# A change to a kernel

A Trainium2 kernel in raw Bass. Each change is traced through the code before it is run; then its result is given, and at the end why.

## The inputs

From the reference program:

~~~python
D_MODEL = 1024
BATCH = 1
SEQ = 512
DEPTH = 2
N_MIXERS = 2
N_MLA_LAYERS = (DEPTH + N_MIXERS - 1) // N_MIXERS
N_RNN_LAYERS = DEPTH // N_MIXERS
N_HEADS = 16
Q_LORA = 384
KV_LORA = 256
QK_NOPE = 64
QK_ROPE = 32
QK_HEAD = QK_NOPE + QK_ROPE
V_HEAD = 64
ROPE_THETA = 10000.0
Q_BLOCK = 128
D_RNN = D_MODEL
RNN_BLOCKS = 4
RNN_BW = D_RNN // RNN_BLOCKS
CONV_W = 4
LRU_C = 8.0
N_EXPERTS = 32
N_GROUPS = 8
EXPERTS_PER_GROUP = N_EXPERTS // N_GROUPS
TOP_K = 2
D_EXPERT = 512
MOE_BLOCK = 128
EPS = 1e-6
kernel_name = "hybrid_mla_rglru_grouped_moe_adaln"
~~~

The reference program's inputs, by name, type and shape:

~~~text
x: float32 [1, 512, 1024]
c: float32 [1, 1024]
positions: int32 [1, 512]
norm_mix: float32 [2, 1024]
norm_ffn: float32 [2, 1024]
w_ada: float32 [2, 1024, 6144]
b_ada: float32 [2, 6144]
mla_w_in: float32 [1, 1024, 672]
mla_q_a_norm: float32 [1, 384]
mla_kv_a_norm: float32 [1, 256]
mla_w_q_b: float32 [1, 384, 1536]
mla_w_kv_b: float32 [1, 256, 2048]
mla_q_norm: float32 [1, 96]
mla_k_norm: float32 [1, 96]
mla_w_o: float32 [1, 1024, 1024]
rnn_w_in: float32 [1, 1024, 2048]
rnn_conv_w: float32 [1, 4, 1024]
rnn_conv_b: float32 [1, 1024]
rnn_lam_f: float32 [1, 1024]
rnn_w_rf: float32 [1, 4, 256, 256]
rnn_b_rf: float32 [1, 1024]
rnn_w_if: float32 [1, 4, 256, 256]
rnn_b_if: float32 [1, 1024]
rnn_lam_b: float32 [1, 1024]
rnn_w_rb: float32 [1, 4, 256, 256]
rnn_b_rb: float32 [1, 1024]
rnn_w_ib: float32 [1, 4, 256, 256]
rnn_b_ib: float32 [1, 1024]
rnn_w_o: float32 [1, 1024, 1024]
w_router: float32 [1024, 32]
router_bias: float32 [32]
moe_w_gu: float32 [2, 32, 1024, 1024]
moe_w_dn: float32 [2, 32, 512, 1024]
~~~

## The kernel

This version passes the check below. Parts that the changes do not touch are left out, as marked.

~~~python
from contextlib import ExitStack
import numpy as np
import concourse.bass as bass
from concourse import mybir
P = 128
F32 = mybir.dt.float32
I32 = mybir.dt.int32
ALU = mybir.AluOpType
ACT = mybir.ActivationFunctionType
AX = mybir.AxisListType
D = 1024
SEQ = 512
KT = D // P
TT = SEQ // P
HALF = 512
# ... lines 16 to 20 left out
NE, NG, EPG = 32, 8, 4
# ... lines 22 to 36 left out
ROWS = 32
TILES = P // ROWS
# ... lines 39 to 69 left out
VROW = {}
# ... lines 71 to 75 left out
    VCOUNT[_name] = _rows
    _n += _rows
# ... lines 78 to 86 stand in the diff
    _stage(f"lat{_i}", "AD")
    if _i == TT - 1:
        _stage("ffncols0", "DD")
    if _i:
        _stage(f"latT{_i - 1}", "AD")
_stage("q0", "AAA")
_stage(f"latT{TT - 1}", "AD")
for _i in range(1, TT):
    _stage(f"q{_i}", "AAA")
# ... lines 96 to 107 stand in the diff
_stage("xb0", "DD")
for _b in range(NBLK):
    _stage(f"gate_r{_b}", "AA")
# ... lines 111 to 121 stand in the diff
def trunk(nc, x, c, positions, norm_mix, norm_ffn, w_ada, b_ada, mla_w_in, mla_q_a_norm, mla_kv_a_norm,
          mla_w_q_b, mla_w_kv_b, mla_q_norm, mla_k_norm, mla_w_o, rnn_w_in, rnn_conv_w, rnn_conv_b,
# ... lines 124 to 126 left out
    with ctx:
        def sb(name, shape, dt=F32):
            return ctx.enter_context(nc.sbuf_tensor(name, shape, dt))
        def sem(name):
            return ctx.enter_context(nc.semaphore(name))
        ps = ctx.enter_context(nc.psum_tensor("ps", [P, 8, HALF], F32))
# ... lines 133 to 138 left out
        arena = sb("arena", [P, 18944])
        x_tok = sb("x_tok", [P, TT, D])
        gate_bc = sb("gate_bc", [P, 2, D])
        ident = sb("ident", [P, P])
        ones = sb("ones", [P, P])
        before = sb("before", [P, P])
# ... lines 145 to 156 left out
        scale_col = sb("scale_col", [P, 4, KT])
        shift_col = sb("shift_col", [P, 4, KT])
        ss = sb("ss", [P, TT])
        std = sb("std", [P, TT])
        rstd = sb("rstd", [P, TT])
        eps = sb("eps", [P, 1])
        ropeg = sb("ropeg", [P, 2, ROPE])
        pos_i = sb("pos_i", [P, TT], I32)
        router_w = sb("router_w", [P, KT, NE])
# ... lines 166 to 190 left out
        def view(t, off, *dims):
            n = 1
            for d in dims:
                n *= d
            v = t[:, off:off + n]
            if len(dims) == 2:
                v = v.rearrange("p (a b) -> p a b", a=dims[0])
            elif len(dims) == 3:
                v = v.rearrange("p (a b c) -> p a b c", a=dims[0], b=dims[1])
            assert len(dims) < 4
            return v
        hT = view(arena, 0, KT, SEQ)
# ... lines 203 to 223 left out
        mla_small = sb("mla_small", [P, 576])
# ... lines 225 to 241 left out
        q_gain = view(mla_small, 568, 1)
        q_flat = view(arena, 0, TT * H * QK)
        kv_flat = view(arena, 6144, TT * H * (NOPE + VH))
# ... lines 245 to 250 stand in the diff
        xn_rnn = view(arena, 10240, TT, D)
        pad = SEQ + 3
        xb_pad = view(arena, 10240, 2, pad)
        xc_ = [view(ring_gu0, n * 2 * SEQ, 2, SEQ) for n in range(2)]
        gate_ = [view(ring_gu0, (2 + n) * 2 * SEQ, 2, SEQ) for n in range(2)]
        gtmp = view(arena, 13320, 2, SEQ)
        r_s = view(arena, 14344, 4, SEQ)
# ... lines 258 to 261 left out
        scores = view(arena, 16384, TT, NE)
# ... lines 263 to 281 left out
        xn_moe = view(arena, 12288, TT, D)
# ... lines 283 to 291 left out
        S = {}
        for name in (
                "x_in", "c_in", "rows_in", "misc_in", "brow_in", "pool_const", "mrow_set", "mrow_in", "c_ready", "ada_in0", "ada_in1",
                "ada_in2", "ada_in3", "cols_made", "ffn_in", "more_pe", "more_pool",
                "ada_used", "unit", "a_free", "d_free", "dve_order", "act_order", "pool_order", "pool_step", "cols_set",
                "mod_ready", "resid_ready", "ss_ready", "rstd_ready", "xn_ready", "w_in_in", "w_qb_in", "w_kvb_in",
# ... lines 298 to 304 stand in the diff
                "stage_in2", "stage_used", "acc1_zero", "acc1_bias", "y_in0", "y_in1", "y_in2", "y_in3", "ov_done", "out_done",
# ... lines 306 to 308 left out
        OV = [{n: ctx.enter_context(nc.semaphore(f"more{l}_{n}")) for n in (
            "w_in", "idx", "gathered", "xT_made", "xT_ready", "gu_done", "sil", "hmid", "hmidT",
# ... lines 311 to 317 stand in the diff
            return not (isinstance(value, int) and value <= 0)
        def emptied(g):
            who, n = evacuated(g)
            return S["a_free" if who == "A" else "d_free"], n
        def last_of(name, count):
            return {OWNER[g]: g for g in range(STAGES[name], STAGES[name] + count)}.values()
        def mine(name, count, who):
            return [(n, STAGES[name] + n) for n in range(count) if OWNER[STAGES[name] + n] == who]
        def in_order(eng, name):
            n = [0]
            def then(ins):
                n[0] += 1
                ins.then_inc(S[name], 1)
                eng.wait_ge(S[name], n[0])
# ... lines 332 to 359 left out
        def _(sp):
            def load_ada(n):
                ch, hf = divmod(n, 2)
# ... lines 363 to 369 left out
            sp.dma_start(x_tok[:, :, :], x[0].rearrange("(i p) d -> p i d", p=P)).then_inc(S["x_in"], 16)
# ... lines 371 to 394 left out
            for l in range(2):
                if l == 0:
# ... lines 397 to 399 left out
                    for r in range(2 * KT):
                        for j in range(3):
                            if r:
                                sp.wait_ge(S["stage_used"], 3 * (r - 1) + j + 1)
# ... lines 404 to 410 stand in the diff
                    sp.dma_start(xn_dram.rearrange("(i p) d -> p i d", p=P), xn_moe).then_inc(S["xn_saved"], 16)
                    sp.dma_start(DN[1].rearrange("p k n -> p (k n)"), dn_rows(l, 1)).then_inc(S["dn_in1"], 16)
                    sp.wait_ge(S["unit"], STAGES["ada1g"] + 4)
                    sp.dma_start(GU[1].rearrange("p k n -> p (k n)"), gu_rows(l, 1)).then_inc(S["gu_in1"], 16)
                else:
                    sp.dma_start(w_o, rnn_w_o[0].rearrange("(k p) n -> p k n", p=P)).then_inc(S["w_o_in"], 16)
                    for b in range(1, NBLK):
# ... lines 418 to 421 left out
                        sp.wait_ge(S["unit"], STAGES[f"rg{b - 1}"] + 8)
# ... lines 423 to 429 stand in the diff
                    sp.dma_start(xn_dram.rearrange("(i p) d -> p i d", p=P), xn_moe).then_inc(S["xn_saved"], 16)
# ... lines 431 to 440 left out
                sp.wait_ge(S["order_ready"], l + 1)
# ... lines 442 to 472 left out
        def _(pool):
# ... lines 474 to 502 left out
            g.memset(eps[:, :], EPS).then_inc(S["pool_const"], 1)
# ... lines 504 to 531 left out
            for l in range(2):
                if l == 1:
                    for b in range(NBLK):
                        gate_s = gate_[b % 2]
                        pool.wait_ge(S["a_free"], evacuated(STAGES[f"gate_r{b}"] + 1)[1])
                        then(g.tensor_tensor(gtmp, gate_s, gate_s, ALU.mult))
                        then(g.tensor_scalar(gtmp, gtmp, 0.044715, 1.0, ALU.mult, ALU.add))
                        g.tensor_tensor(gtmp, gtmp, gate_s, ALU.mult).then_inc(S["gz_ready"], 1)
                        pool.wait_ge(S["gs_ready"], b + 1)
# ... lines 541 to 547 stand in the diff
                def gather(t):
                    if t >= 2:
                        pool.wait_ge(S["xT_made"], NU * l + t - 1)
                    for q in range(TILES):
                        col = column(*BLOCKS[TILES * t + q])
                        part = slice(q * ROWS, (q + 1) * ROWS)
                        g.indirect_dma_start(xg[part, t % 2, :], None, xn_dram,
                                             bass.IndirectOffsetOnAxis(ap=tok_idx[0:ROWS, col:col + 1], axis=0),
                                             bounds_check=SEQ - 1, oob_is_err=False).then_inc(S[f"gathered{t % 2}"], 16)
# ... lines 557 to 575 left out
                with pool.Fori(0, MAX_EXTRA) as u:
                    with pool.If(n_more > u):
# ... lines 578 to 581 left out
                        g.indirect_dma_start(xg[0:ROWS, MORE_SET, :], None, xn_dram,
                                             bass.IndirectOffsetOnAxis(ap=idx_in[0:ROWS, :], axis=0),
                                             bounds_check=SEQ - 1, oob_is_err=False).then_inc(o["gathered"], 16)
# ... lines 585 to 601 left out
        def _(pe):
            mm, tr = nc.tensor.matmul, nc.tensor.transpose
# ... lines 604 to 608 left out
            tr(bank(g)[:, 0:NVROW], vrows[:, :], ident[0:NVROW, 0:NVROW]).then_inc(S["unit"], 1)
            tr(bank(g + 1)[:, 0:48], brows[:, :], ident[0:48, 0:48]).then_inc(S["unit"], 1)
            tr(bank(g + 2)[:, 0:7], mrows[:, :], ident[0:7, 0:7]).then_inc(S["unit"], 1)
# ... lines 612 to 616 left out
            def sum_rows(g, acc, r, hf):
                half = acc[:, hf * HALF:(hf + 1) * HALF]
                if r is None:
                    return mm(bank(g), ones[:, :], half, start=True, stop=True)
                mm(bank(g), ones[:, :], half, start=True, stop=False)
                return mm(bank(g), pick[:, r, :], gate_bias[:, hf * HALF:(hf + 1) * HALF], start=False, stop=True)
            def norm_transposes(u, ks=range(KT)):
# ... lines 624 to 646 stand in the diff
            sum_columns(2, gate_bc[:, 0, :], 0, 0)
            norm_transposes(0, range(KT - 1))
            pe.wait_ge(S["ada_used"], 4)
            sum_columns(2, gate_bc[:, 1, :], KT, 0).then_inc(S["cols_made"], 1)
            pe.wait_ge(S["mod_ready"], 1)
            norm_transposes(0, range(KT - 1, KT))
            pe.wait_ge(S["w_in_in"], 16)
# ... lines 654 to 660 stand in the diff
                        last = mm(bank(g)[:, 0:width], hT[:, k, i * P:(i + 1) * P],
                                  w_in[:, k, hf * HALF:hf * HALF + width], start=(k == 0), stop=(k == KT - 1))
                    last.then_inc(S["unit"], 1)
            def lat_transposes(i):
                for last_unit in last_of(f"lat{i}", 2):
# ... lines 666 to 672 stand in the diff
            def q_tile(i):
# ... lines 674 to 680 stand in the diff
                    last.then_inc(S["unit"], 1)
            lat_tile(0)
# ... lines 683 to 685 left out
            lat_transposes(1)
# ... lines 687 to 693 stand in the diff
            pe.wait_ge(S["w_qb_in"], 16)
# ... lines 695 to 699 left out
            pe.wait_ge(*emptied(STAGES[f"latT{TT - 1}"] + 1))
# ... lines 701 to 715 stand in the diff
                pe.wait_ge(*emptied(last_unit))
            for last_unit in last_of("gate0", 4):
                pe.wait_ge(*emptied(last_unit))
# ... lines 719 to 777 left out
                head_step(H // 2, p, tail=True)
# ... lines 779 to 786 stand in the diff
            pe.wait_ge(S["w_o_in"], 16)
            for last_unit in last_of("oT", 8):
                pe.wait_ge(*emptied(last_unit))
# ... lines 790 to 796 stand in the diff
            pe.wait_ge(S["stage_used"], 3 * KT)
            columns1("ada1a", (0, 1), 2)
            for l in range(2):
                if l == 1:
                    norm_transposes(2)
                    for last_unit in last_of("norm2", 8):
                        pe.wait_ge(*emptied(last_unit))
                    def channels(name, b, w, w_sem):
# ... lines 805 to 812 stand in the diff
                            last.then_inc(S["unit"], 1)
                    channels("xb", 0, w_xb, "wx_in")
                    for b in range(NBLK):
# ... lines 816 to 819 left out
                        pe.wait_ge(S["xc_ready"], b + 1)
# ... lines 821 to 828 stand in the diff
                            last.then_inc(S["unit"], 1)
# ... lines 830 to 832 left out
                    for ks in (range(ready), range(ready, KT)):
                        if ks[0]:
# ... lines 835 to 867 stand in the diff
                for i in range(TT):
                    for j in range(i + 1):
                        last = mm(bank(g + 1)[:, i * NE:(i + 1) * NE], (before if j == i else ones)[:, :],
# ... lines 871 to 882 stand in the diff
                              stop=(n == 2 * TT - 1))
                last.then_inc(S["unit"], 1)
                pe.wait_ge(S["hot_wt_ready"], l + 1)
                for n in range(2 * TT):
# ... lines 887 to 895 stand in the diff
                for last_unit in last_of(f"slots{l}", 2):
                    pe.wait_ge(*emptied(last_unit))
                if l == 0:
                    for last_unit in last_of("ada1b", 1):
                        pe.wait_ge(*emptied(last_unit))
                    for last_unit in last_of("ada1g", 4):
                        pe.wait_ge(*emptied(last_unit))
                base = NB * l
                def rows_transposed(t):
                    pe.wait_ge(S[f"gathered{t % 2}"], ((NU - t % 2 + 1) // 2 * l + t // 2 + 1) * 16 * TILES)
# ... lines 906 to 980 left out
        def _(act):
# ... lines 982 to 1008 left out
            def rms_stats(u):
                xn = NORM_XN[u]
                for i in range(TT):
                    if u == 0:
                        act.wait_ge(S["x_in"], 16)
                    else:
                        act.wait_ge(S["resid_ready"], 4 * (u - 1) + i + 1)
                    last = A(xn[:, i, :], x_tok[:, i, :], ACT.Square, accum_out=ss[:, i:i + 1])
                then(last)
                A(std[:, :], ss[:, :], ACT.Sqrt, bias=eps[:, :], scale=1.0 / D).then_inc(S["ss_ready"], 1)
            def modulated(u):
                act.wait_ge(S["mod_ready"], u + 1)
                for k, g in mine(f"norm{u}", KT, "A"):
                    act.wait_ge(S["unit"], g + 1)
                    A(hT[:, k, :], bank(g), ACT.Identity, scale=scale_col[:, u, k:k + 1],
                      bias=shift_col[:, u, k:k + 1]).then_inc(S["a_free"], 1)
# ... lines 1025 to 1075 left out
            for n in range(4):
                for i in range(TT):
                    g = STAGES["kv"] + 4 * n + i
                    act.wait_ge(S["unit"], g + 1)
                    A(kv_tok[:, i, 4 * n:4 * n + 4, :].rearrange("p h d -> p (h d)"), bank(g), ACT.Copy,
                      scale=lat_r[:, 1, i:i + 1]).then_inc(S["a_free"], 1)
# ... lines 1082 to 1093 left out
            def head_step(it, p, last_pair=False, tail=False):
                s = it * 8 + p
                if not tail:
# ... lines 1097 to 1099 left out
                    A(probs[:, p % 2, :], ps[:, 2 + p % 4, :], ACT.Exp, bias=nmax[:, p % 4:p % 4 + 1],
                      accum_out=rsum[:, p // 4, p % 4:p % 4 + 1]).then_inc(S["p_ready"], 1)
# ... lines 1102 to 1119 left out
            for k, g in mine("oT", 8, "A"):
                act.wait_ge(S["unit"], g + 1)
                A(oT[:, k, :], bank(g), ACT.Copy).then_inc(S["a_free"], 1)
            def columns1(name, u):
                g = STAGES[name]
                act.wait_ge(S["unit"], g + 1)
                A(shift_col[:, u, :], bank(g)[:, 0:KT], ACT.Copy)
                A(scale_col[:, u, :], bank(g)[:, KT:2 * KT], ACT.Copy).then_inc(S["a_free"], 1)
            for l in range(2):
                if l == 1:
                    rms_stats(2)
                    modulated(2)
                    for b in range(NBLK):
                        if counts(b - 1):
                            act.wait_ge(S["y_ready"], b - 1)
                        for m, g in mine(f"gate_r{b}", 2, "A"):
                            act.wait_ge(S["unit"], g + 1)
                            A(gate_[b % 2][:, m, :], bank(g), ACT.Copy).then_inc(S["a_free"], 1)
                        act.wait_ge(S["gz_ready"], b + 1)
                        A(gtmp, gtmp, ACT.Sigmoid, scale=GELU_SCALE).then_inc(S["gs_ready"], 1)
                        if counts(b):
                            act.wait_ge(S["y_ready"], b)
                        for n in range(8):
# ... lines 1143 to 1148 left out
                            last.then_inc(S["a_free"], 1)
                        act.wait_ge(S["a_free"], evacuated(STAGES[f"rg{b}"] + 7)[1])
                        for dr in range(2):
                            for m in range(2):
                                last = A(t_s[:, dr * 2 + m, :], r_s[:, dr * 2 + m, :], ACT.Tanh,
                                         scale=lam_c[:, dr, 2 * b + m:2 * b + m + 1])
                        last.then_inc(S["t_ready"], 1)
# ... lines 1156 to 1169 stand in the diff
                        hf = n % 2
                        if n < 2:
                            A(gate_bc[:, 0, hf * HALF:(hf + 1) * HALF], bank(g), ACT.Copy).then_inc(S["a_free"], 1)
                        else:
                            for q in range(2):
                                part = slice((2 * hf + q) * ROWS, (2 * hf + q + 1) * ROWS)
                                last = A(gate_bc[part, 1, QD:2 * QD], bank(g)[part, q * QD:(q + 1) * QD], ACT.Copy)
                            last.then_inc(S["a_free"], 1)
                base = NB * l
                u = 2 * l + 1
                def rows_out(t):
                    act.wait_ge(S["xT_made"], NU * l + t + 1)
                    if t >= 2:
                        act.wait_ge(S["gu_done"], base + TILES * (t - 1))
                    for k in range(4):
                        last = A(xgT[:, t % 2, k, :], ps[:, 0, k * P:(k + 1) * P], ACT.Identity,
                                 scale=scale_col[:, u, k:k + 1], bias=shift_col[:, u, k:k + 1])
# ... lines 1187 to 1189 left out
                def more_blocks():
# ... lines 1191 to 1194 left out
                    with act.Fori(0, MAX_EXTRA) as ub:
                        with act.If(n_more > ub):
                            act.wait_ge(o["xT_made"], ub + 1)
                            for k in range(KT):
                                last = A(xgT[:, MORE_SET, k, :], ps[:, k // 4, (k % 4) * P:(k % 4 + 1) * P], ACT.Identity,
                                         scale=scale_col[:, u, k:k + 1], bias=shift_col[:, u, k:k + 1])
                            last.then_inc(o["xT_ready"], 1)
                            act.wait_ge(o["gu_done"], ub + 1)
                            A(hsil[:, 0, :], ps[:, 2, 0:QF], ACT.Silu).then_inc(o["sil"], 1)
# ... lines 1204 to 1213 left out
        def _(dve):
            then = in_order(dve, "dve_order")
            v = nc.vector
            def ada_half(n):
                ch, hf = divmod(n, 2)
# ... lines 1219 to 1254 left out
                dve.sem_inc(S["mod_ready"], 1)
# ... lines 1256 to 1261 left out
                v.tensor_copy(dst[:, :], bank(g)[:, 0:width]).then_inc(S["d_free"], 1)
# ... lines 1263 to 1275 left out
            def normalise(u):
                xn = NORM_XN[u]
                dve.wait_ge(S["ss_ready"], u + 1)
                then(v.reciprocal(rstd[:, :], std[:, :]))
                for i in range(TT):
                    v.tensor_scalar(xn[:, i, :], x_tok[:, i, :], rstd[:, i:i + 1], None, ALU.mult
                                    ).then_inc(S["xn_ready"], 1)
            def modulated(u):
                for k, g in mine(f"norm{u}", KT, "D"):
                    dve.wait_ge(S["unit"], g + 1)
                    v.tensor_scalar(hT[:, k, :], bank(g), scale_col[:, u, k:k + 1], shift_col[:, u, k:k + 1],
                                    ALU.mult, ALU.add).then_inc(S["d_free"], 1)
# ... lines 1288 to 1302 left out
                v.tensor_copy(lat[:, i, HALF:LAT], bank(g)[:, 0:LAT - HALF]).then_inc(S["d_free"], 1)
# ... lines 1304 to 1397 left out
            for n, g in mine("gate0", 4, "D"):
                dve.wait_ge(S["unit"], g + 1)
                if n < 2:
                    v.tensor_copy(gate_bc[:, 0, n * HALF:(n + 1) * HALF], bank(g)).then_inc(S["d_free"], 1)
                else:
                    for q in range(2):
                        part = slice((2 * (n - 2) + q) * ROWS, (2 * (n - 2) + q + 1) * ROWS)
# ... lines 1405 to 1417 left out
            def head_step(it, p, last_pair=False, tail=False):
# ... lines 1419 to 1431 left out
                if p % 4 == 2 and not (isinstance(s, int) and s < 6):
                    hv = it * 2 + p // 4 - 1
                    dve.wait_ge(S["p_ready"], s - 2)
                    v.reciprocal(rrec, rsum[:, (p // 4 + 1) % 2, :]).then_inc(S["rrec_ready"], 1)
# ... lines 1436 to 1454 left out
            for k, g in mine("oT", 8, "D"):
                dve.wait_ge(S["unit"], g + 1)
                v.tensor_copy(oT[:, k, :], bank(g)).then_inc(S["d_free"], 1)
# ... lines 1458 to 1460 left out
            then(v.reciprocal(z, z))
# ... lines 1462 to 1466 left out
                then(v.tensor_scalar(ser, ser, 1.0 / odd, None, ALU.add))
# ... lines 1468 to 1473 stand in the diff
                for i in range(TT):
                    for hf in range(2):
# ... lines 1476 to 1482 stand in the diff
                                        ).then_inc(S["d_free"], 1)
                        dve.wait_ge(S["d_free"], evacuated(g)[1])
                        ins = v.tensor_tensor(x_tok[:, i, part], x_tok[:, i, part], prod[:, hf, :], ALU.add)
                    ins.then_inc(S["resid_ready"], 1)
            for l in range(2):
                if l == 1:
                    normalise(2)
# ... lines 1490 to 1493 left out
                    def convolution(b):
# ... lines 1495 to 1499 left out
                        for m, g in mine(f"xb{b}", 2, "D"):
                            dve.wait_ge(S["unit"], g + 1)
                            v.tensor_copy(xb_pad[:, m, 2:2 + SEQ], bank(g)).then_inc(S["d_free"], 1)
                        dve.wait_ge(S["d_free"], evacuated(STAGES[f"xb{b}"] + 1)[1])
                        for tap in range(4):
                            for m in range(2):
# ... lines 1506 to 1508 left out
                                if tap == 0:
                                    bias = vcols[:, VROW["conv_b"] + ch:VROW["conv_b"] + ch + 1]
# ... lines 1511 to 1518 left out
                    for b in range(NBLK):
# ... lines 1520 to 1527 left out
                        for dr in range(2):
                            part = slice(2 * dr, 2 * dr + 2)
# ... lines 1530 to 1536 left out
                            then(v.tensor_copy(i_s[:, part, first].rearrange("p m o -> p (m o)"), first_s[:, part]))
# ... lines 1538 to 1541 left out
                                                          ALU.mult, ALU.add))
                        then(v.tensor_tensor(rc_s[:, 0:2, :], rc_s[:, 0:2, :], rc_s[:, 2:4, :], ALU.add))
# ... lines 1544 to 1554 stand in the diff
                quad = flat(biased).rearrange("p (g e) -> p g e", e=EPG)
                then(v.tensor_tensor(pairs[:, :, 0:3], quad[:, :, 0:3], quad[:, :, 1:4], ALU.add))
                then(v.tensor_tensor(pairs[:, :, 3:5], quad[:, :, 0:2], quad[:, :, 2:4], ALU.add))
                then(v.tensor_tensor(pairs[:, :, 5:6], quad[:, :, 0:1], quad[:, :, 3:4], ALU.add))
                then(v.tensor_reduce(flat(gs[:, 0, :, :]), pairs[:, :, :], AX.X, ALU.max))
                def along(t, n):
                    return t.rearrange("p (i o) -> p i o", o=1).to_broadcast([P, TT, n])
# ... lines 1562 to 1580 left out
                v.tensor_tensor(chosen[:, :, :], one1, one2, ALU.add).then_inc(S["chosen_ready"], 1)
# ... lines 1582 to 1598 left out
                v.tensor_copy(cnt, bank(g)[:, 0:NE]).then_inc(S["d_free"], 1)
# ... lines 1600 to 1606 left out
                v.tensor_copy(order_i[0:NE, :], ord_f[0:NE, NE:NE + 1]).then_inc(S["order_ready"], 1)
# ... lines 1608 to 1665 left out
                v.tensor_copy(wtab[:, :], bank(gs_ + 1)[:, 0:NCOL]).then_inc(S["d_free"], 1)
# ... lines 1667 to 1741 left out
                    v.tensor_tensor(x_tok[:, i, :], x_tok[:, i, :], y[:, D:2 * D], ALU.add).then_inc(S["resid_ready"], 1)
# ... lines 1743 to 1747 left out
def kernel(**inputs):
# ... lines 1749 to 1754 left out
    for name in _INS:
        a = _np.ascontiguousarray(inputs[name])
        arrays[f"in_{name}_dram"] = a
        args.append(nc.dram_tensor(f"in_{name}_dram", a.shape, _mybir.dt.from_np(a.dtype), kind="ExternalInput").ap())
    for i, (shape, dtype) in enumerate(_OUTS):
        dt = _mybir.dt.from_np(_np.dtype(dtype))
        args.append(nc.dram_tensor(f"out_{i}_dram", shape, dt, kind="ExternalOutput").ap())
# ... lines 1762 to 1765 left out
~~~

## The check

Each version is built for the chip and then run in the instruction-level simulator with its race detector on. The run must end, and the outputs must be finite and agree with the reference within bounds. A version can fail by a data race, a semaphore race, a deadlock, NaN or inf, wrong values, a read of memory that it has not written, or a refusal by the build. The simulator fills memory that was never written with NaN and refuses most reads of bytes that still belong to an earlier tile.

## Change 1, to the kernel above

~~~diff
--- before.py
+++ after.py
@@ -78,9 +78,23 @@
 NVROW = _n
 STAGES = {}
 OWNER = []
-def _stage(name, owners):
+BANK = []
+def _stage(name, owners, banks=None):
     STAGES[name] = len(OWNER)
-    OWNER.extend(owners)
+    for n, owner in enumerate(owners):
+        BANK.append(len(OWNER) % 8 if banks is None else banks[n])
+        OWNER.append(owner)
+def _project_and_route(l):
+    for n in range(2 * TT):
+        _stage(f"proj{l}_{n}", "D", [n])
+        if n == 1:
+            _stage(f"shift{l}", "A", [0])
+        if n in (2, 4):
+            _stage(f"tile{l}_{n // 2 - 1}", "AA", [n - 2, n - 1])
+        if n in (6, 7):
+            _stage(f"tile{l}_{n - 4}", "AD", [2 * (n - 4), 2 * (n - 4) + 1])
+    _stage(f"logits{l}", "AD", [0, 1])
+    _stage(f"fold{l}", "D", [2])
 _stage("setup", "DDD")
 _stage("norm0", "AD" * 4)
 for _i in range(TT):
@@ -96,12 +110,10 @@
 _stage("kv", "A" * 16)
 _stage("gate0", "DDDD")
 _stage("oT", "AD" * 4)
-_stage("proj0", "D" * 8)
+_project_and_route(0)
 _stage("ada1a", "A")
-_stage("norm1", "AD" * 4)
-_stage("logits0", "A")
+_stage("rank0", "DD")
 _stage("ada1b", "A")
-_stage("rank0", "DD")
 _stage("ada1g", "AAAA")
 _stage("slots0", "DD")
 _stage("norm2", "AD" * 4)
@@ -111,11 +123,11 @@
     if _b < NBLK - 1:
         _stage(f"xb{_b + 1}", "DD")
     _stage(f"rg{_b}", "A" * 8)
-_stage("proj1", "D" * 8)
-_stage("norm3", "AD" * 4)
-_stage("logits1", "A")
+_project_and_route(1)
 _stage("rank1", "DD")
 _stage("slots1", "DD")
+def before_in_bank(g):
+    return max((n for n in range(g) if BANK[n] == BANK[g]), default=-1)
 def evacuated(g):
     who = OWNER[g]
     return who, sum(1 for o in OWNER[:g + 1] if o == who)
@@ -245,6 +257,13 @@
         o_heads = view(ring_dn1, 0, TT, H, VH)
         rope_k_tmp = view(arena, 17728, 4, TT * RH)
         prod = view(arena, 16896, 2, HALF)
+        xT = view(arena, 6144, 2, KT * P)
+        lgT = view(arena, 4096, SEQ)
+        w_route = view(mla_small, 0, KT, NE)
+        w_shift = view(mla_small, KT * NE, KT, NE)
+        shift_bc = view(mla_small, KT * NE, NE)
+        shift_sum = view(mla_small, 2 * KT * NE, NE)
+        folder = view(mla_small, 2 * KT * NE + NE, NE)
         w_xb = view(arena, 4096, KT, 2 * P)
         w_gt = view(arena, 6144, KT, 2 * P)
         w_rg = view(arena, 8192, 8, 2 * P)
@@ -298,7 +317,7 @@
                 "w_o_in", "angle_ready", "trig_ready", "ropeq_done", "lat_stat", "lat_scaled", "sq_ready", "sq_used", "qk_var",
                 "qk_std", "rope_done", "qkn_ready", "qkT_made", "qT_ready", "kT_ready", "s_ready", "nmax_ready",
                 "p_ready", "pT_made", "pT_a", "pT_d", "pv_done", "rrec_ready", "o_done", "router_in",
-                "scores_ready", "chosen_ready", "order_ready", "hot_ready", "hot_wt_ready", "xn_saved",
+                "scores_ready", "route_ready", "chosen_ready", "order_ready", "hot_ready", "hot_wt_ready", "xn_saved",
                 "slots_ready", "more_ready", "xg_clear", "gathered0", "gathered1", "scattered0",
                 "scattered1", "scattered2", "scattered3", "gu_in0", "gu_in1", "gu_in2", "dn_in0", "dn_in1", "dn_in2", "gu_done", "dn_done", "xT_made",
                 "xT_a", "xT_d", "sil_ready", "hmid_ready", "hmidT_ready", "yo_ready", "stage_in0", "stage_in1",
@@ -311,7 +330,7 @@
             "dn_done", "yo", "scattered")} for l in range(2)]
         block = ctx.enter_context(nc.Block())
         def bank(g):
-            return ps[:, g % 8, :]
+            return ps[:, BANK[g], :]
         def chunk(u, k):
             return slice(k, D, KT) if u % 2 else slice(k * P, (k + 1) * P)
         def counts(value):
@@ -404,7 +423,7 @@
                             ch = 3 * (r // KT) + j
                             sp.dma_start(stage[:, j, :], w_ada_v[1][:, r % KT, ch * D:(ch + 1) * D]
                                          ).then_inc(S[f"stage_in{j}"], 16)
-                    sp.wait_ge(S["unit"], STAGES["proj0"] + 8)
+                    sp.wait_ge(S["unit"], STAGES["proj0_7"] + 1)
                     sp.dma_start(GU[0].rearrange("p k n -> p (k n)"), gu_rows(l, 0)).then_inc(S["gu_in0"], 16)
                     sp.dma_start(DN[0].rearrange("p k n -> p (k n)"), dn_rows(l, 0)).then_inc(S["dn_in0"], 16)
                     sp.wait_ge(S["xn_ready"], 4 * 2)
@@ -423,7 +442,7 @@
                         load_rg(b)
                     sp.wait_ge(S["y_ready"], NBLK)
                     sp.dma_start(GU[1].rearrange("p k n -> p (k n)"), gu_rows(l, 1)).then_inc(S["gu_in1"], 16)
-                    sp.wait_ge(S["unit"], STAGES["proj1"] + 8)
+                    sp.wait_ge(S["unit"], STAGES["proj1_7"] + 1)
                     sp.dma_start(GU[0].rearrange("p k n -> p (k n)"), gu_rows(l, 0)).then_inc(S["gu_in0"], 16)
                     sp.dma_start(DN[0].rearrange("p k n -> p (k n)"), dn_rows(l, 0)).then_inc(S["dn_in0"], 16)
                     sp.wait_ge(S["xn_ready"], 4 * 4)
@@ -541,7 +560,6 @@
                         then(g.tensor_tensor(gate_s, gate_s, gtmp, ALU.mult))
                         pool.sem_inc(S["gelu_ready"], 1)
                 pool.wait_ge(S["xn_saved"], 16 * (l + 1))
-                pool.wait_ge(S["unit"], STAGES[f"norm{2 * l + 1}"] + 8)
                 g.memset(xg[:, :, :], 0.0).then_inc(S["xg_clear"], 1)
                 pool.wait_ge(S["xg_clear"], l + 1)
                 pool.wait_ge(S["slots_ready"], l + 1)
@@ -624,23 +642,66 @@
                 xn = NORM_XN[u]
                 for k in ks:
                     g = STAGES[f"norm{u}"] + k
-                    if g >= 8:
-                        pe.wait_ge(*emptied(g - 8))
+                    if before_in_bank(g) >= 0:
+                        pe.wait_ge(*emptied(before_in_bank(g)))
                     for i in range(TT):
                         if k == 0:
                             pe.wait_ge(S["xn_ready"], 4 * u + i + 1)
                         last = tr(bank(g)[:, i * P:(i + 1) * P], xn[:, i, chunk(u, k)], ident[:, :])
                     last.then_inc(S["unit"], 1)
+            def shift_logits(l):
+                g = STAGES[f"shift{l}"]
+                pe.wait_ge(*emptied(before_in_bank(g)))
+                pe.wait_ge(S["route_ready"], l + 1)
+                mm(bank(g)[:, 0:NE], ones[:, :], shift_sum, start=True, stop=True).then_inc(S["unit"], 1)
+            def tile_transposed(l, i):
+                pe.wait_ge(S["resid_ready"], 8 * l + i + 1)
+                for part in range(2):
+                    g = STAGES[f"tile{l}_{i}"] + part
+                    pe.wait_ge(*emptied(before_in_bank(g)))
+                    for k in range(4):
+                        last = tr(bank(g)[:, k * P:(k + 1) * P], x_tok[:, i, chunk(1, 4 * part + k)], ident[:, :])
+                    last.then_inc(S["unit"], 1)
+            def tile_logits(l, i):
+                g = STAGES[f"logits{l}"] + i // (TT - 1)
+                if i in (0, TT - 1):
+                    pe.wait_ge(*emptied(before_in_bank(g)))
+                for part in range(2):
+                    pe.wait_ge(*emptied(STAGES[f"tile{l}_{i}"] + part))
+                for k in range(KT):
+                    s_ = k % TILES
+                    last = mm(bank(g)[s_ * NE:(s_ + 1) * NE, i * P:(i + 1) * P], w_route[:, k, :],
+                              xT[:, i % 2, k * P:(k + 1) * P], start=(k < TILES), stop=(k >= KT - TILES))
+                return last
+            def route_beside(l, n):
+                if n == 1:
+                    shift_logits(l)
+                if n in (2, 4, 6):
+                    if n > 2:
+                        tile_logits(l, n // 2 - 2)
+                    tile_transposed(l, n // 2 - 1)
+                if n == 2 * TT - 1:
+                    tile_logits(l, TT - 2).then_inc(S["unit"], 1)
+                    tile_transposed(l, TT - 1)
+                    tile_logits(l, TT - 1).then_inc(S["unit"], 1)
+                    g = STAGES[f"fold{l}"]
+                    pe.wait_ge(*emptied(before_in_bank(g)))
+                    for i in range(TT):
+                        if i in (0, TT - 1):
+                            pe.wait_ge(*emptied(STAGES[f"logits{l}"] + i // (TT - 1)))
+                        last = mm(bank(g)[:, i * NE:(i + 1) * NE], lgT[:, i * P:(i + 1) * P], folder,
+                                  start=True, stop=True)
+                    last.then_inc(S["unit"], 1)
             def project_out(l, src):
                 for i in range(TT):
                     for hf in range(2):
-                        g = STAGES[f"proj{l}"] + 2 * i + hf
-                        if g >= 8:
-                            pe.wait_ge(*emptied(g - 8))
+                        g = STAGES[f"proj{l}_{2 * i + hf}"]
+                        pe.wait_ge(*emptied(before_in_bank(g)))
                         for k in range(KT):
                             last = mm(bank(g), src[:, k, i * P:(i + 1) * P], w_o[:, k, hf * HALF:(hf + 1) * HALF],
                                       start=(k == 0), stop=(k == KT - 1))
                         last.then_inc(S["unit"], 1)
+                        route_beside(l, 2 * i + hf)
             for last_unit in last_of("setup", 3):
                 pe.wait_ge(*emptied(last_unit))
             pe.wait_ge(S["ada_used"], 2)
@@ -654,7 +715,7 @@
             def lat_tile(i):
                 for hf, width in enumerate((HALF, LAT - HALF)):
                     g = STAGES[f"lat{i}"] + hf
-                    pe.wait_ge(*emptied(g - 8))
+                    pe.wait_ge(*emptied(before_in_bank(g)))
                     for k in range(KT):
                         if i == 0 and hf == 0:
                             pe.wait_ge(*emptied(STAGES["norm0"] + k))
@@ -666,7 +727,7 @@
                     pe.wait_ge(*emptied(last_unit))
                 for part, chunks in enumerate((range(0, 3), range(3, 5))):
                     g = STAGES[f"latT{i}"] + part
-                    pe.wait_ge(*emptied(g - 8))
+                    pe.wait_ge(*emptied(before_in_bank(g)))
                     for n, ch in enumerate(chunks):
                         last = tr(bank(g)[:, n * P:(n + 1) * P], lat[:, i, ch * P:(ch + 1) * P], ident[:, :])
                     last.then_inc(S["unit"], 1)
@@ -674,7 +735,7 @@
                 pe.wait_ge(*emptied(STAGES[f"latT{i}"]))
                 for n in range(3):
                     g = STAGES[f"q{i}"] + n
-                    pe.wait_ge(*emptied(g - 8))
+                    pe.wait_ge(*emptied(before_in_bank(g)))
                     for k in range(3):
                         last = mm(bank(g), latT[:, k, i * P:(i + 1) * P], w_qb[:, k, n * HALF:(n + 1) * HALF],
                                   start=(k == 0), stop=(k == 2))
@@ -687,7 +748,7 @@
             lat_tile(3)
             for n in range(2):
                 g = STAGES["ffncols0"] + n
-                pe.wait_ge(*emptied(g - 8))
+                pe.wait_ge(*emptied(before_in_bank(g)))
                 pe.wait_ge(S["ada_used"], 2 * (n + 3))
                 sum_columns(g, gate_bc[:, n, :], 0, 1).then_inc(S["unit"], 1)
             lat_transposes(2)
@@ -701,15 +762,15 @@
             for n in range(4):
                 for i in range(TT):
                     g = STAGES["kv"] + 4 * n + i
-                    pe.wait_ge(*emptied(g - 8))
+                    pe.wait_ge(*emptied(before_in_bank(g)))
                     for k in range(2):
                         last = mm(bank(g), latT[:, 3 + k, i * P:(i + 1) * P], w_kvb[:, k, n * HALF:(n + 1) * HALF],
                                   start=(k == 0), stop=(k == 1))
                     last.then_inc(S["unit"], 1)
             for n in range(4):
                 g = STAGES["gate0"] + n
-                if g >= 8:
-                    pe.wait_ge(*emptied(g - 8))
+                if before_in_bank(g) >= 0:
+                    pe.wait_ge(*emptied(before_in_bank(g)))
                 pe.wait_ge(S["ada_used"], 2 * (n // 2 + 5))
                 sum_rows(g, gate_bc[:, n // 2, :], n // 2, n % 2).then_inc(S["unit"], 1)
             for last_unit in last_of("kv", 16):
@@ -779,8 +840,8 @@
             pe.wait_ge(S["o_done"], H)
             for k in range(KT):
                 g = STAGES["oT"] + k
-                if g >= 8:
-                    pe.wait_ge(*emptied(g - 8))
+                if before_in_bank(g) >= 0:
+                    pe.wait_ge(*emptied(before_in_bank(g)))
                 for i in range(TT):
                     last = tr(bank(g)[:, i * P:(i + 1) * P], o_tok[:, i, k * P:(k + 1) * P], ident[:, :])
                 last.then_inc(S["unit"], 1)
@@ -790,7 +851,7 @@
             project_out(0, oT)
             def columns1(name, chunks, u):
                 g = STAGES[name]
-                pe.wait_ge(*emptied(g - 8))
+                pe.wait_ge(*emptied(before_in_bank(g)))
                 for n, ch in enumerate(chunks):
                     last = sum_columns(g, acc1[ch], n * KT, u)
                 last.then_inc(S["unit"], 1)
@@ -805,8 +866,8 @@
                         pe.wait_ge(S[w_sem], 16 * (b + 1))
                         for m in range(2):
                             g = STAGES[f"{name}{b}"] + m
-                            if g >= 8:
-                                pe.wait_ge(*emptied(g - 8))
+                            if before_in_bank(g) >= 0:
+                                pe.wait_ge(*emptied(before_in_bank(g)))
                             for k in range(KT):
                                 last = mm(bank(g), w[:, k, m * P:(m + 1) * P], hT[:, k, :],
                                           start=(k == 0), stop=(k == KT - 1))
@@ -821,8 +882,8 @@
                         for n in range(8):
                             mat, m = divmod(n, 2)
                             g = STAGES[f"rg{b}"] + n
-                            if g >= 8:
-                                pe.wait_ge(*emptied(g - 8))
+                            if before_in_bank(g) >= 0:
+                                pe.wait_ge(*emptied(before_in_bank(g)))
                             for k in range(2):
                                 last = mm(bank(g), w_rg[:, 2 * mat + k, m * P:(m + 1) * P], xc_[b % 2][:, k, :],
                                           start=(k == 0), stop=(k == 1))
@@ -835,33 +896,19 @@
                             pe.wait_ge(S["y_ready"], NBLK)
                         for n in range(2 * TT):
                             i, hf = divmod(n, 2)
-                            g = STAGES["proj1"] + n
+                            g = STAGES[f"proj1_{n}"]
                             if ks[0] == 0:
-                                pe.wait_ge(*emptied(g - 8))
+                                pe.wait_ge(*emptied(before_in_bank(g)))
                             for k in ks:
                                 last = mm(bank(g), yT[:, k, i * P:(i + 1) * P], w_o[:, k, hf * HALF:(hf + 1) * HALF],
                                           start=(k == 0), stop=(k == KT - 1))
                             if ks[0]:
                                 last.then_inc(S["unit"], 1)
-                norm_transposes(2 * l + 1)
-                for last_unit in last_of(f"norm{2 * l + 1}", 8):
-                    pe.wait_ge(*emptied(last_unit))
-                pe.wait_ge(S["router_in"], 16)
-                g = STAGES[f"logits{l}"]
-                if g >= 8:
-                    pe.wait_ge(*emptied(g - 8))
-                for i in range(TT):
-                    for k in range(KT):
-                        last = mm(bank(g)[:, i * NE:(i + 1) * NE], hT[:, k, i * P:(i + 1) * P], router_w[:, k, :],
-                                  start=(k == 0), stop=(k == KT - 1))
-                last.then_inc(S["unit"], 1)
-                if l == 0:
-                    pe.wait_ge(S["stage_used"], 6 * KT)
-                    columns1("ada1b", (3, 4), 3)
+                                route_beside(1, n)
                 pe.wait_ge(S["chosen_ready"], l + 1)
                 g = STAGES[f"rank{l}"]
                 for n in range(2):
-                    pe.wait_ge(*emptied(g + n - 8))
+                    pe.wait_ge(*emptied(before_in_bank(g + n)))
                 for j in range(TT):
                     last = mm(bank(g)[:, 0:NE], ones[:, :], chosen[:, j, :], start=(j == 0), stop=(j == TT - 1))
                 last.then_inc(S["unit"], 1)
@@ -871,12 +918,14 @@
                                   chosen[:, j, :], start=(j == 0), stop=(j == i))
                 last.then_inc(S["unit"], 1)
                 if l == 0:
+                    pe.wait_ge(S["stage_used"], 6 * KT)
+                    columns1("ada1b", (3, 4), 3)
                     for n in range(4):
-                        pe.wait_ge(*emptied(STAGES["ada1g"] + n - 8))
+                        pe.wait_ge(*emptied(before_in_bank(STAGES["ada1g"] + n)))
                         sum_rows(STAGES["ada1g"] + n, acc1[(2, 5)[n // 2]], None, n % 2).then_inc(S["unit"], 1)
                 g = STAGES[f"slots{l}"] - 2
                 for n in range(2, 4):
-                    pe.wait_ge(*emptied(g + n - 8))
+                    pe.wait_ge(*emptied(before_in_bank(g + n)))
                 for n in range(2 * TT):
                     pe.wait_ge(S["hot_ready"], 2 * TT * l + n + 1)
                     last = mm(bank(g + 2)[:, 0:NCOL], hot_row[:, n, :], hot_col[:, n, :], start=(n == 0),
@@ -887,9 +936,7 @@
                     last = mm(bank(g + 3)[:, 0:NCOL], hot_wt[:, n, :], hot_col[:, n, :], start=(n == 0),
                               stop=(n == 2 * TT - 1))
                 last.then_inc(S["unit"], 1)
-                for last_unit in last_of(f"norm{2 * l + 1}", 8):
-                    pe.wait_ge(*emptied(last_unit))
-                for last_unit in last_of(f"logits{l}", 1):
+                for last_unit in last_of(f"logits{l}", 2):
                     pe.wait_ge(*emptied(last_unit))
                 for last_unit in last_of(f"rank{l}", 2):
                     pe.wait_ge(*emptied(last_unit))
@@ -1156,14 +1203,34 @@
                         act.wait_ge(S["t_ready"], b + 1)
                         act.wait_ge(S["rc_ready"], b + 1)
                         A(t_s, t_s, ACT.Sqrt).then_inc(S["st_ready"], 1)
-                rms_stats(2 * l + 1)
+                def square(i):
+                    act.wait_ge(S["resid_ready"], 8 * l + i + 1)
+                    return A(xn_moe[:, i, :], x_tok[:, i, :], ACT.Square, accum_out=ss[:, i:i + 1])
+                g = STAGES[f"shift{l}"]
+                act.wait_ge(S["unit"], g + 1)
+                A(shift_bc, bank(g)[:, 0:NE], ACT.Copy).then_inc(S["a_free"], 1)
+                for i in range(TT - 1):
+                    square(i)
+                    for part, g in mine(f"tile{l}_{i}", 2, "A"):
+                        act.wait_ge(S["unit"], g + 1)
+                        A(xT[:, i % 2, part * HALF:(part + 1) * HALF], bank(g), ACT.Copy).then_inc(S["a_free"], 1)
+                g = STAGES[f"tile{l}_{TT - 1}"]
+                last = square(TT - 1)
+                act.wait_ge(S["unit"], g + 1)
+                A(xT[:, (TT - 1) % 2, 0:HALF], bank(g), ACT.Copy).then_inc(S["a_free"], 1)
+                g = STAGES[f"logits{l}"]
+                act.wait_ge(S["unit"], g + 1)
+                A(lgT[:, 0:(TT - 1) * P], bank(g)[:, 0:(TT - 1) * P], ACT.Copy).then_inc(S["a_free"], 1)
+                then(last)
+                A(std[:, :], ss[:, :], ACT.Sqrt, bias=eps[:, :], scale=1.0 / D).then_inc(S["ss_ready"], 1)
+                act.wait_ge(S["d_free"], evacuated(STAGES[f"fold{l}"])[1])
+                A(scores.rearrange("p i e -> p (i e)"), scores.rearrange("p i e -> p (i e)"), ACT.Sigmoid
+                  ).then_inc(S["scores_ready"], 1)
+                act.wait_ge(S["rstd_ready"], l + 2)
+                for i in range(TT):
+                    A(xn_moe[:, i, :], x_tok[:, i, :], ACT.Copy, scale=rstd[:, i:i + 1]).then_inc(S["xn_ready"], 1)
                 if l == 0:
                     columns1("ada1a", 2)
-                modulated(2 * l + 1)
-                (_, g), = mine(f"logits{l}", 1, "A")
-                act.wait_ge(S["unit"], g + 1)
-                A(scores.rearrange("p i e -> p (i e)"), bank(g)[:, 0:TT * NE], ACT.Sigmoid).then_inc(S["a_free"], 1)
-                if l == 0:
                     columns1("ada1b", 3)
                     for n, g in mine("ada1g", 4, "A"):
                         act.wait_ge(S["unit"], g + 1)
@@ -1468,6 +1535,35 @@
             then(v.tensor_tensor(ser, ser, z, ALU.mult))
             then(v.scalar_tensor_tensor(out=ser, in0=ser, scalar=2.0, in1=lam_t[:, 2, :], op0=ALU.mult, op1=ALU.add))
             then(v.tensor_scalar(ser, ser, LRU_C / 2, None, ALU.mult))
+            def route_weights(l):
+                u = 2 * l + 1
+                dve.wait_ge(S["mod_ready"], u + 1)
+                dve.wait_ge(S["router_in"], 16)
+                if l == 0:
+                    v.tensor_reduce(folder, ident.rearrange("p (s e) -> p e s", s=TILES), AX.X, ALU.add)
+                per_k = lambda t: t.rearrange("p (k o) -> p k o", o=1).to_broadcast([P, KT, NE])
+                v.tensor_tensor(w_route, router_w[:, :, :], per_k(scale_col[:, u, :]), ALU.mult)
+                then(v.tensor_tensor(w_shift, router_w[:, :, :], per_k(shift_col[:, u, :]), ALU.mult))
+                v.tensor_reduce(shift_sum, w_shift.rearrange("p k e -> p e k"), AX.X, ALU.add
+                                ).then_inc(S["route_ready"], 1)
+            def tile_out(l, i):
+                (_, g), = mine(f"tile{l}_{i}", 2, "D")
+                dve.wait_ge(S["unit"], g + 1)
+                v.tensor_copy(xT[:, i % 2, HALF:2 * HALF], bank(g)).then_inc(S["d_free"], 1)
+            def logits_out(l):
+                dve.wait_ge(S["ss_ready"], 2 * l + 2)
+                v.reciprocal(rstd[:, :], std[:, :]).then_inc(S["rstd_ready"], 1)
+                g = STAGES[f"logits{l}"] + 1
+                dve.wait_ge(S["unit"], g + 1)
+                v.tensor_copy(lgT[:, (TT - 1) * P:SEQ], bank(g)[:, (TT - 1) * P:SEQ]).then_inc(S["d_free"], 1)
+                g = STAGES[f"fold{l}"]
+                dve.wait_ge(S["unit"], g + 1)
+                dve.wait_ge(S["rstd_ready"], l + 2)
+                dve.wait_ge(S["a_free"], evacuated(STAGES[f"shift{l}"])[1])
+                for i in range(TT):
+                    last = v.scalar_tensor_tensor(out=scores[:, i, :], in0=bank(g)[:, i * NE:(i + 1) * NE],
+                                                  scalar=rstd[:, i:i + 1], in1=shift_bc, op0=ALU.mult, op1=ALU.add)
+                last.then_inc(S["d_free"], 1)
             def residual(l):
                 if l == 0:
                     dve.wait_ge(S["acc1_bias"], 48)
@@ -1476,7 +1572,9 @@
                         if l == 0:
                             for j in range(3):
                                 ada_row(KT + 2 * i + hf, j, 3 + j)
-                        g = STAGES[f"proj{l}"] + 2 * i + hf
+                        if 2 * i + hf == 2 * TT - 1:
+                            tile_out(l, TT - 2)
+                        g = STAGES[f"proj{l}_{2 * i + hf}"]
                         part = slice(hf * HALF, (hf + 1) * HALF)
                         dve.wait_ge(S["unit"], g + 1)
                         v.tensor_tensor(prod[:, hf, :], bank(g), gate_bc[:, 0, part], ALU.mult
@@ -1544,11 +1642,12 @@
                         dve.wait_ge(S["gelu_ready"], b + 1)
                         v.tensor_tensor(yT[:, 2 * b:2 * b + 2, :], rc_s[:, 0:2, :], gate_s, ALU.mult
                                         ).then_inc(S["y_ready"], 1)
+                route_weights(l)
                 residual(l)
-                normalise(2 * l + 1)
-                modulated(2 * l + 1)
+                tile_out(l, TT - 1)
+                logits_out(l)
                 flat = lambda t: t.rearrange("p i e -> p (i e)")
-                dve.wait_ge(S["a_free"], evacuated(STAGES[f"logits{l}"])[1])
+                dve.wait_ge(S["scores_ready"], l + 1)
                 dve.wait_ge(S["misc_in"], 64)
                 then(v.tensor_tensor(biased[:, :, :], scores[:, :, :],
                                      rbias.rearrange("p (o e) -> p o e", o=1).to_broadcast([P, TT, NE]), ALU.add))
~~~

### Trace

1. The hunks, in order.
- `_stage` gains `banks`, and `BANK` is recorded. `_project_and_route(l)` makes `proj{l}_n` (bank n, D), `shift` (bank 0, A), `tile{l}_0` (banks 0,1, AA), `tile{l}_1` (2,3, AA), `tile{l}_2` (4,5, AD), `tile{l}_3` (6,7, AD), `logits` (0,1, AD) and `fold` (2, D).
- norm1, norm3 and the old logits stages go; rank0 moves ahead of ada1b; `before_in_bank` is added.
- Views: xT at arena 6144..8192, lgT at 4096..4608; in mla_small w_route 0..256, w_shift 256..512, shift_bc 256..288, shift_sum 512..544, folder 544..576.
- Semaphore `route_ready` is added. `bank(g)` uses BANK. SP waits name `proj{l}_7`. Pool loses its norm wait before the xg memset.
- PE gains `shift_logits`, `tile_transposed`, `tile_logits` and `route_beside`; many bank waits use `before_in_bank`; the norm transposes and old logits matmuls go; ada1b follows rank0.
- ACT gets per-tile squares, xT copies, the lgT copy, sigmoid, and xn_moe scaling.
- DVE gets `route_weights`, `tile_out`, `logits_out`, and a wait on `scores_ready`.

2. Stage numbering. Let G be the number of proj0_0. In order: proj_0 G, proj_1 G+1, shift G+2, proj_2 G+3, tile_0 G+4 and G+5, proj_3 G+6, proj_4 G+7, tile_1 G+8 and G+9, proj_5 G+10, proj_6 G+11, tile_2 G+12 and G+13, proj_7 G+14, tile_3 G+15 and G+16, logits G+17 and G+18, fold G+19. Every consumer waits for `unit >= g + 1`, so PE must increment `unit` in exactly this order.

3. PE increments, first trips. n=0: G+1. n=1: proj_1 brings G+2, `shift_logits` G+3, matching shift's wait G+3. n=2: proj_2 G+4, then tile_0 brings G+5 and G+6. Its waits are G+5 and G+6, so these agree. The tile_0 banks: bank 0 was last shift (A), bank 1 proj_1 (D); both are waited for through `before_in_bank`.

4. Middle trip. n=4: proj_4 gives G+8. `tile_logits(l, 0)` runs without an increment, then tile_1 gives G+9 and G+10, as the numbering asks. n=6: proj_6 G+12, `tile_logits(l, 1)` silent, tile_2 G+13 and G+14. Also agreed.

5. Last trip. n=7: proj_7 gives G+15. Then the code issues `tile_logits(l, TT - 2).then_inc(S["unit"], 1)`, which gives G+16. Only after it comes `tile_transposed(l, TT - 1)`, giving G+17 and G+18, then the last logits G+19 and fold G+20. The numbering put tile_3 before both logits stages, whereas PE signals one logits stage first. Does a consumer notice?

6. ACT for tile_3: `g = STAGES[f"tile{l}_{TT - 1}"]` is G+15, and `act.wait_ge(S["unit"], g + 1)` needs G+16. That value arrives when the logits matmul of tile 2 ends, before any tile_3 transpose has finished. ACT then copies bank 6 into `xT[:, 1, 0:HALF]` while PE writes bank 6 with four transposes. Could another wait close it? `square(TT - 1)` waits for resid_ready 8l+4; PE waits for the same value before its transposes. Both are released by the same DVE instruction, so nothing places the transposes before the copy. The square takes time, but duration is no ordering.

7. DVE for tile_3: `tile_out(l, TT - 1)` picks g = G+16 and waits for G+17. That is signalled by the last transpose into bank 6 (part 0). The four transposes into bank 7 are still to come or running, and DVE reads bank 7. Its earlier work was the residual add, which came before those transposes. This read too is unordered against the writes. The Trainium skill's PSUM page says two engines on one bank and quadrant at once collide, and that the chip does not arbitrate.

8. Do the remaining logits waits repair it? ACT's lgT copy waits for G+18, which PE reaches after the logits of tile 2, so it is safe. DVE's logits copy waits for G+19 and fold for G+20, both exact. Only tile_3 is early. For l=1 the same `route_beside(1, n)` runs in the second ks pass, giving the same shift.

9. Can a deadlock come first? PE at n=7 waits in `tile_logits(l, 2)` for tile_2 part 1, which DVE frees in `tile_out(l, TT - 2)` before it waits for proj_7; in D order proj_0..6, tile_2 part 1, proj_7 this matches `evacuated`. Tile_2 part 0 is freed by ACT after resid_ready 8l+3, which DVE gives after proj_5. `tile_transposed(l, 3)` needs resid_ready 8l+4, reached once proj_7 is evacuated. No cycle forms. `rstd_ready` is waited for at l+2 while one increment per l is printed; the earlier increment, if any, is in lines left out.

10. xT reuse: slot 0 is rewritten for tile 2 after unit G+13, and `tile_logits(0)` precedes that in PE order; the Trainium skill's TensorE page says matmuls complete in program order. Slot 1 for tile 3 is rewritten after G+16, past `tile_logits(1)`. So the shifted count leaves that reuse protected.

11. `tile_logits` shapes: stationary [128,32], moving [128,128], output at partitions 0, 32, 64 or 96. `start=(k < TILES)` opens each quadrant once and k=4..7 closes it. Tiles 0..2 share bank 0 in different columns, and each is complete before the next start clears bits, so data stays. `folder` sums four identity blocks, giving the 128-by-32 fold. Index agreement: chunk(1, k) is the stride-8 slice, and scale_col[:, u, k] follows k.

12. mla_small: shift_bc overlays w_shift, but ACT writes it after the shift matmul, which waits for `route_ready` from the reduce that read w_shift. `v.tensor_reduce(folder, ...)` and the `w_route` product are PE operands read after that same later DVE increment. Earlier readers of mla_small are largely in lines left out.

13. The pool wait removed guarded xg against norm; what xg overlays is not printed. Operand legality: DVE's new PSUM reads take one PSUM tensor each, and ACT copies fp32 from PSUM, both allowed.

14. Weighing: the miscount at n=7 is certain from the printed lines, and makes ACT's bank 6 read and DVE's bank 7 read unordered with PE's transposes, in l=0 already. Actual timing may happen to give stale or right values, but a race detector should object at the first such pair. Forecast: a data race in PSUM on the last tile of the first routing.

Verdict before the run: it fails with a data race (chance of passing: 4 in 100).

### Result

The version failed with a data race.

~~~text
PsumBankConflict: PSUM bank conflict (core 0): PE WRITE(ps) and the earlier Activation READ(ps) both use PSUM bank 6, partitions 0-31, and nothing orders them: the earlier instruction is Activation instruction #238 and engine PE is only synchronized with Activation instructions through #236.
Prior Instruction I-11786 : ACT Activation wait:S[unit]>=85 out=[dt.float32@arena_set+7168:[[18944, 128], [1, 512]]] in=[dt.float32@ps_set+3072:[[4096, 128], [1, 512]], 0, 1, 0] func=ActivationFunctionType.Copy  update:S[a_free]++1
Current Instruction I-3934 :  PE Matmult wait:S[d_free]>=32 out=[dt.float32@ps_set+3072:[[4096, 128], [1, 128]]] in=[dt.float32@ident_set:[[128, 128], [1, 128]], dt.float32@x_tok_set+3072:[[4096, 128], [8, 128]]] start_tensor_calc=True stop_tensor_calc=True is_transpose=True tile_size=(128, 128) tile_position=(0, 0) 
~~~

## Trying a fix

Steps 5 and 6 found it. With G = 69, ACT's `S[unit]>=85` is tile_3's G+16, given by `tile_logits(l, TT - 2)`; PE's bank-6 transpose, waiting `d_free>=32` (proj_6), follows. PE must signal in stage order; swapping its two calls also cures step 7's bank 7.

~~~diff
--- before.py
+++ after.py
@@ -682,6 +682,6 @@
                     tile_transposed(l, n // 2 - 1)
                 if n == 2 * TT - 1:
+                    tile_transposed(l, TT - 1)
                     tile_logits(l, TT - 2).then_inc(S["unit"], 1)
-                    tile_transposed(l, TT - 1)
                     tile_logits(l, TT - 1).then_inc(S["unit"], 1)
                     g = STAGES[f"fold{l}"]
~~~

Unit now reaches G+16 and G+17 with tile_3's two halves, G+18 and G+19 with the logits, matching every consumer. Tile 3 fills slot 1 after `tile_logits(l, 1)`; tile 2 stays in slot 0. `resid_ready` needs no later PE work, so no cycle appears. The total is unchanged. The remaining risk is a fault hidden behind this one: `rstd_ready` at l+2, or overlays of arena and mla_small in left-out lines. Passing is somewhat more likely than not. Chance of passing: 66 in 100.

The patched version passed the check.

The run confirms that swapping the two PE calls removes the bank 6 race and that nothing else fails the check; the patched version was not run on a chip. The patch cures the fault, on bank 7 too. It gives up an overlap: the tile 2 logits now stand behind `resid_ready` at 8l+4, which on PE only the tile 3 transposes need. The stage table is another place to mend, with the first logits stage numbered ahead of `tile{l}_3`. The two logits stages could then no longer be addressed as neighbours.

## Why change 1 failed

The deciding rule comes from the code: one semaphore, `unit`, counts every stage, so a consumer's count guards its bank only if its own stage's increment, or one that PE gives after it, brings that count. Before the change the table held `norm1` ahead of `logits0`, and PE ran all the norm transposes ahead of the logits matmuls. A chip would be harmed too: the count is early there as well, so ACT can take stale data, and the Trainium skill's PSUM page says overlapping accesses of two engines to one bank and quadrant are not arbitrated (not run).

The trace in hindsight. Steps 5 and 6 decided it, and they hold. The result settles step 6's doubt whether another wait orders bank 6. Step 7's second early wait, DVE on bank 7 at G+17, is not named by the message and was not reached; in the patched version that count comes from the last transpose into bank 7. Steps 9, 12 and 13 lean in part on left-out lines: an earlier `rstd_ready` increment, earlier readers of mla_small, and what xg overlays. The patched version met no fault at any of them.

To carry over. When a change interleaves stages that share one counting semaphore, list the producer's increments in issue order beside the stage table, including the last trip, and check that each consumer's count cannot be reached before its own stage has signalled. A count that a later increment brings is safe for the data, as with ACT's `lgT` copy in step 8, provided that this increment is on a compute instruction of the engine that computed the stage (there a PE transpose), not on a nop or `sem_inc`, and does not itself depend on the consumer.
